# A change to a kernel

A Trainium2 kernel in raw Bass. Each change is traced through the code before it is run; then its result is given, and at the end why.

## The inputs

From the reference program:

~~~python
D_MODEL = 1024
BATCH = 1
SEQ = 256
DEPTH = 1
N_MEM = 256
HEAD_DIM = 64
N_GMLP_GROUPS = 6
N_FOX_HEADS = 6
N_MEM_HEADS = 4
D_GMLP = N_GMLP_GROUPS * HEAD_DIM
D_FOX = N_FOX_HEADS * HEAD_DIM
D_MEMQ = N_MEM_HEADS * HEAD_DIM
D_MIX = D_GMLP + D_FOX + D_MEMQ
D_IN = 2 * D_GMLP + 3 * D_FOX + N_FOX_HEADS + D_MEMQ
CHUNK = 128
Q_BLOCK = 128
D_FF = 4 * D_MODEL
RMS_EPS = 1e-6
NEG_INF = -1e30
DEPTH_2 = 2
N_MIXERS = 2
A_HEADS = 16
A_KV_HEADS = 2
A_HEAD_DIM = 64
WINDOW = 128
BLOCK = 128
NUM_BUCKETS = 32
MAX_DISTANCE = 128
B_HEADS = 16
Q_LORA = 256
KV_LORA = 128
QK_NOPE = 64
QK_ROPE = 32
V_DIM = 64
ROPE_BASE = 10000.0
D_FF_2 = 2816
EPS = 1e-6
NEG = -1e30
N_A_LAYERS = (DEPTH_2 + 1) // 2
N_B_LAYERS = DEPTH_2 // 2
A_IN_COLS = (A_HEADS + 2 * A_KV_HEADS) * A_HEAD_DIM
B_IN_COLS = Q_LORA + KV_LORA + QK_ROPE
_drawn_inputs = setup_inputs
def setup_inputs(seed=0):
    out = dict(first_inputs(seed))
    for name, value in second_inputs(seed + 1).items():
        if name != "x":
            out[name + "_2"] = value
    return out
def setup_inputs(seed=0):
    import zlib
    import numpy as np
    out = dict(_drawn_inputs(seed))
    spreads = {}
    factors = {'norm_mem': 8.0,
     'gmlp_v_norm': 3.056,
     'ffn_norm1_2': 3.314,
     'mix_norm_2': 3.024,
     'ffn_norm2_2': 3.421,
     'a_q_gain_2': 8.0,
     'a_k_gain_2': 8.0,
     'a_sinks_2': 4.31,
     'b_q_norm_2': 8.0,
     'b_kv_norm_2': 5.047,
     'b_q_gain_2': 8.0,
     'b_k_gain_2': 8.0}
    for name, (base, spread) in spreads.items():
        noise = np.random.default_rng([zlib.crc32(name.encode()), seed]).standard_normal(out[name].shape)
        drawn = base * np.exp(spread * noise) if base else spread * noise
        out[name] = __import__('jax').numpy.asarray(drawn.astype(out[name].dtype))
    for name, factor in factors.items():
        out[name] = (out[name] * factor).astype(out[name].dtype)
    return out
~~~

## The kernel

This version passes the check below. Parts that the changes do not touch are left out, as marked.

~~~python
import math
from contextlib import ExitStack
import concourse.bass as bass
from concourse import mybir
F32 = mybir.dt.float32
F32R = mybir.dt.float32r
I32 = mybir.dt.int32
ALU = mybir.AluOpType
ACT = mybir.ActivationFunctionType
AX = mybir.AxisListType
P = 128
TT = 2
TOK = TT * P
D = 1024
KD = D // P
# ... lines 16 to 18 left out
RAW = 6
RING = 3
BLK = 2048
STAGES = ["M1", "F0", "F1", "MA", "F2", "F3", "MB", "F4"]
def build(nc, i, out):
    blocks = []
    first = {}
    def columns(w, c, n):
        return w[:, c:c + n].rearrange("(k p) n -> p k n", p=P)
    M1_TILES = (0, 1, 6, 7, 2, 3, 4, 5)
    def rows_of_two(w, tile):
        return w[tile * P:(tile + 2) * P, :].rearrange("(k p) n -> p k n", p=P)
# ... lines 31 to 37 stand in the diff
    blocks += [columns(i["w_in"][0], c, 256) for c in (768, 1024, 1280, 1926)]
    first["out"] = len(blocks)
    blocks += [rows_of_two(i["w_out"][0], tile) for tile in M1_TILES[::2]]
    first["F0"] = len(blocks)
    for s in range(I0 + 1 if "F0" in STAGES else 0):
        if s < I0:
            blocks.append(columns(i["w_ff1"][0], 256 * s, 256))
# ... lines 45 to 52 left out
        first[stage] = len(blocks)
# ... lines 54 to 80 left out
    gain_sources = [i["norm_mem"], i["norm_pre_mix"], i["norm_pre_ffn"], i["ffn_norm1_2"], i["mix_norm_2"], i["ffn_norm2_2"]]
    GAIN_ROWS = 9 * KD
    gain_at = [KD * place for place in (0, 1, 2, 3, 5, 7, 4, 6, 8)]
    with ExitStack() as ctx:
        def sb(name, shape, dt=F32):
            return ctx.enter_context(nc.sbuf_tensor(name, shape, dt))
        def sem(name):
            return ctx.enter_context(nc.semaphore(name))
# ... lines 89 to 101 left out
        gain_rows = scratch[0:GAIN_ROWS, 0:P]
        gain_col = sb("gain_col", [P, GAIN_ROWS])
        diag = sb("diag", [P, TT, P])
        arena = sb("arena", [P, 10700])
        ident = sb("ident", [P, P])
# ... lines 107 to 109 left out
        rstd = sb("rstd", [P, 64])
# ... lines 111 to 113 left out
        ps = ctx.enter_context(nc.psum_tensor("ps", [P, 8, 512], F32))
        landed = [sem(f"landed{s}") for s in range(RAW)]
        hi_ready = sem("hi_ready")
        lo_ready = sem("lo_ready")
        block_used = sem("block_used")
        post_gain_landed = sem("post_gain_landed")
        gain_landed = sem("gain_landed")
        gain_psum = sem("gain_psum")
        gain_ready = sem("gain_ready")
        mem_landed = [sem(f"mem_landed{t}") for t in range(TT)]
        x_landed = sem("x_landed")
# ... lines 125 to 128 left out
        sumsq_ready = sem("sumsq_ready")
        tokens_scaled = sem("tokens_scaled")
        h_psum = sem("h_psum")
        h_hi_ready = sem("h_hi_ready")
        h_lo_ready = sem("h_lo_ready")
        y_sumsq = sem("y_sumsq")
        norm_rstd = sem("norm_rstd")
# ... lines 136 to 149 left out
            instruction.then_inc(act_step, 1)
            nc.scalar.wait_ge(act_step, chain["act"])
        def pool_then(instruction):
# ... lines 153 to 164 stand in the diff
            return [home(ring, b).rearrange("p (k n) -> p k n", k=shape(b)[0]) for ring in (w_hi, w_lo)]
        def load(b, source=None, turn=0):
            if b >= RAW:
                nc.sync.wait_ge(lo_ready, b - RAW + 1 + RAW * turn)
            source = blocks[b] if source is None else source
            nc.sync.dma_start(raw[:, b % RAW, 0:size(b)].rearrange("p (k n) -> p k n", k=shape(b)[0]), source).then_inc(landed[b % RAW], 16)
            if 0 <= b - STORE_LAG < CHUNKS:
                bias_store(b - STORE_LAG)
        def size(b):
            k, n = shape(b)
            return k * n
# ... lines 176 to 183 stand in the diff
        def split_block(b, turn=0):
            if b >= NB:
                return
            nc.vector.wait_ge(hi_ready, b + 1 + RAW * turn)
            n = size(b)
            nc.vector.tensor_tensor(home(w_lo, b), raw[:, b % RAW, 0:n], home(w_hi, b).bitcast(F32), ALU.subtract).then_inc(lo_ready, 1)
        QUARTERS = 4
        def split_quarter(b, quarter):
# ... lines 192 to 194 left out
            cols = slice(quarter * n, (quarter + 1) * n)
            last = nc.vector.tensor_tensor(home(w_lo, b)[:, cols], raw[:, b % RAW, cols],
                                           home(w_hi, b)[:, cols].bitcast(F32), ALU.subtract)
            if quarter == QUARTERS - 1:
                last.then_inc(lo_ready, 1)
        def keep_busy(bank, count, at=0):
            for _ in range(count):
                nc.tensor.matmul(ps[:, bank, at:at + TOK], ident[:, :], tri[:, 0:TOK], start=True, stop=True, skip_group_check=True)
        def product(to, still, moving, start, stop):
            nc.tensor.matmul(to, still[0], moving[0], start=start, stop=False, skip_group_check=True)
            nc.tensor.matmul(to, still[0], moving[1], start=False, stop=False, skip_group_check=True)
            return nc.tensor.matmul(to, still[1], moving[0], start=False, stop=stop, skip_group_check=True)
        def tokens(k):
            return h_hi[:, k, :], h_lo[:, k, :]
        def features_out(b, to, turn=0, of=tokens):
            nc.tensor.wait_ge(lo_ready, b + 1 + RAW * turn)
            hi, lo = parts(b)
            k_n, cols = shape(b)
# ... lines 213 to 216 left out
            last.then_inc(block_used, 1)
        def wide_features_out(b, bank, turn=0, wait_h=None, amid=None, amid_at=(1, 0)):
            hi, lo = parts(b)
            def of_hi(f, k):
                return nc.tensor.matmul(ps[:, bank + f, :], hi[:, k, f * P:(f + 1) * P], h_both[:, k, :, :].rearrange("p a b -> p (a b)"),
                                        start=wait_h is None and k == 0, stop=wait_h is not None and k == KD - 1, skip_group_check=True)
# ... lines 223 to 252 left out
        def tokens_out_first(b, bank, wait_h):
            nc.tensor.wait_ge(lo_ready, b + 1)
            hi, lo = parts(b)
            cols = shape(b)[1]
            def to(t):
# ... lines 258 to 271 left out
        def tokens_out(b, to, turn=0, h0=0, wait_k=None, half_done=None, before=None, half_count=1, of=tokens):
            nc.tensor.wait_ge(lo_ready, b + 1 + RAW * turn)
            hi, lo = parts(b)
            k_n, cols = shape(b)
# ... lines 276 to 289 left out
        def tokens_half(b, half, bank, wait_h=None):
            nc.tensor.wait_ge(lo_ready, b + 1)
            hi, lo = parts(b)
            k_n, cols = shape(b)
            for t in range(TT):
                for k in range(k_n):
                    h = k_n * half + k
                    if wait_h is not None and t == 0:
                        nc.tensor.wait_ge(h_lo_ready, wait_h + h + 2 - h % 2)
                    last = product(ps[:, bank + t, 0:cols], [part[:, t * P:(t + 1) * P] for part in tokens(h)], (hi[:, k, :], lo[:, k, :]),
                                   h == 0, h == KD - 1)
            last.then_inc(block_used, 1)
        def y_bank(r, t):
            return (6, 0)[t] if STAGES[r][0] == "M" else 4 + 2 * t
        def turned(n, k):
            if n < 2:
                bank, half = k // 2, k % 2
            else:
                bank, half = (2 if n in (2, 5, 8) else 0) + (k if k < 6 else k - 2), k // 6
            return ps[:, bank, half * TOK:(half + 1) * TOK]
        squares = {"h": 0, "y": 0}
        def junk_free():
            if squares["h"]:
                nc.scalar.wait_ge(sumsq_ready, squares["h"])
            if squares["y"]:
                nc.scalar.wait_ge(y_sumsq, squares["y"])
        def tile_squares(n, t, source):
            junk_free()
            squares["h"] += 1
            nc.scalar.activation(junk, source[:, t, :], ACT.Square,
                                 accum_out=sums[:, 2 * n + t:2 * n + t + 1]).then_inc(sumsq_ready, 1)
        def norm_scalar_sums(n, source, ready):
            for t in range(TT):
                ready(nc.scalar, t)
                tile_squares(n, t, source)
        def rsqrt_pool(to, sums_of, count, done, eps=EPS, negate=False):
            n = sums_of.shape[1]
            pool_then(nc.gpsimd.tensor_scalar(to, sums_of, 1.0 / count, eps, ALU.mult, ALU.add))
            last = nc.gpsimd.tensor_tensor(to, to, halves[:, 0:n], ALU.pow)
            if negate:
# ... lines 330 to 361 stand in the diff
        def plain_tensor_turn(n):
            ahead, amid = TURN_IDLE.get(n, (0, 0))
            spare = 2 if n == 2 else 0
            keep_busy(spare, ahead, TOK)
            for t in range(TT):
# ... lines 367 to 369 left out
                for half in range(2):
                    nc.tensor.wait_ge(x_ready, x_halves(n - 2, t, half))
                    for k in range(4 * half, 4 * half + 4):
                        last = nc.tensor.transpose(turned(n, k)[:, t * P:(t + 1) * P], x[:, t, k * P:(k + 1) * P], ident[:, :])
                        if t == TT - 1:
                            last.then_inc(h_psum, 1)
# ... lines 376 to 381 left out
        row = sb("row", [P, TOK])
        y_scale = sb("y_scale", [P, TT])
        row_of_both = row[:, :].unsqueeze(1).to_broadcast([P, 2, TOK])
        def row_vector_diag(n):
            for t in range(TT):
                nc.vector.wait_ge(norm_rstd, 2 * n + t + 1)
# ... lines 388 to 396 left out
        def row_vector_copy(n):
            nc.vector.wait_ge(row_psum, FEED[n] + 1)
            nc.vector.tensor_copy(row[:, :], ps[:, 4, 0:TOK]).then_inc(row_ready, 1)
# ... lines 400 to 409 left out
        def memory_tokens(k):
            return memory_hi[:, k, :], memory_lo[:, k, :]
        def norm_home(n, k):
            return tokens(k) if n else memory_tokens(k)
        def norm_scalar_round(n, ks=range(KD)):
            for k in ks:
                nc.scalar.wait_ge(h_psum, 8 * n + (k + 2 - k % 2 if n < 2 else k + 3 if k in (4, 5) else k + 1))
                if n >= 2 and k >= 6:
                    nc.scalar.wait_ge(h_lo_ready, 8 * n + k - 1)
                nc.scalar.activation(norm_home(n, k)[0], turned(n, k), ACT.Copy, scale=norm_gain(n, k)).then_inc(h_hi_ready, 1)
        def norm_vector_split(n, ks=range(KD)):
            for k in ks:
                nc.vector.wait_ge(h_hi_ready, 8 * n + (k + 2 - k % 2 if n < 2 else k + 1))
                home_hi, home_lo = norm_home(n, k)
                nc.vector.scalar_tensor_tensor(home_lo, turned(n, k), norm_gain(n, k), home_hi.bitcast(F32),
                                               ALU.mult, ALU.subtract).then_inc(h_lo_ready, 1)
# ... lines 426 to 434 left out
        def add_scaled(r, scale):
            for t in range(TT):
                for half in range(2):
# ... lines 438 to 441 left out
                    cols = slice(512 * half, 512 * half + 512)
# ... lines 443 to 472 left out
        def first_normed_vector():
            def with_gain(t, half):
# ... lines 475 to 477 left out
                cols = slice(512 * half, 512 * half + 512)
                nc.vector.tensor_tensor(xn[:, t, cols], ps[:, y_bank(0, t) + half, :], post_gain[:, cols], ALU.mult).then_inc(xn_ready, 1)
            nc.vector.wait_ge(post_gain_landed, 16)
            for t in range(TT):
# ... lines 482 to 485 left out
                for half in range(2):
                    cols = slice(512 * half, 512 * half + 512)
# ... lines 488 to 496 left out
        def add_normed_vector(r, m):
            nc.vector.wait_ge(post_gain_landed, 16 * (m + 1))
            for t in range(TT):
# ... lines 500 to 504 left out
                for half in range(2):
                    cols = slice(512 * half, 512 * half + 512)
                    nc.vector.scalar_tensor_tensor(x[:, t, cols], xn[:, t, cols], rstd[:, c:c + 1], x[:, t, cols],
                                                   ALU.mult, ALU.add).then_inc(x_ready, 1)
        def carve(at, *dims):
            n = 1
            for d in dims:
                n *= d
            ap = arena[:, at:at + n]
            if len(dims) == 2:
                ap = ap.rearrange("p (a b) -> p a b", a=dims[0])
            elif len(dims) == 3:
                ap = ap.rearrange("p (a b c) -> p a b c", a=dims[0], b=dims[1])
            return ap
# ... lines 519 to 534 left out
        class Head:
# ... lines 536 to 544 left out
            def weights(self, t):
                at = t * P if self.causal else t * TOK
# ... lines 547 to 586 left out
        def attention_tensor(heads, between=None, after=None, begun=0, idle={}, idle_bank=None):
# ... lines 588 to 600 left out
        def out_rows(r, b, tile, t, begin, end):
            nc.tensor.wait_ge(lo_ready, b + 1)
            hi, lo = parts(b)
            still = h_hi[:, tile, t * P:(t + 1) * P], h_lo[:, tile, t * P:(t + 1) * P]
            for half in range(2):
                cols = slice(half * 512, (half + 1) * 512)
# ... lines 607 to 610 left out
        def exp_scalar(h):
# ... lines 612 to 616 left out
            if h.sink is not None and e % 2:
                nc.scalar.wait_ge(sink_in_ready, (e - E_A) // 2 + 1)
                both = slice(e % 4 - 1, e % 4 + 1)
                last = nc.scalar.activation(sink_e[:, both, :], sink_e[:, both, :], ACT.Exp)
            last.then_inc(exp_ready, 1)
        def sinks_pool(pair):
            e = pair[0].e
            nc.gpsimd.wait_ge(negmax_ready, e + 2)
            both, h = slice(e % 4, e % 4 + 2), e - E_A
# ... lines 626 to 637 left out
        def attention_scalar(heads, between=None):
# ... lines 639 to 663 left out
        def prob_vector(pair):
            e = pair[0].e
            both = slice(e % 4, e % 4 + 2)
# ... lines 667 to 679 left out
        def attention_vector(heads, between=None, behind=None):
            pairs = pairs_of(heads)
            for n in range(len(pairs) + 4):
# ... lines 683 to 690 left out
                    out_vector(pairs[n - 4][1])
                if 1 <= n <= len(pairs):
# ... lines 693 to 705 stand in the diff
        first_decay = carve(6924, H1, P)
        decay = act[:, :, :].rearrange("p a b -> p (a b)").rearrange("p (h c) -> p h c", h=H1)
        decays = nc.dram_tensor("decays", (H1, TOK), F32, kind="Internal").ap()
# ... lines 709 to 711 left out
        nct = arena[0:6, 7692:7948]
        vgain = carve(7948, 384)
        bs = arena[0:6, 8332:8460]
# ... lines 715 to 717 left out
        bf = small[:, 90:96]
        g1 = [act[:, :, :].rearrange("p a b -> p (a b)")[:, 768 * n:768 * n + 768].rearrange("p (t c) -> p t c", t=TT) for n in range(2)]
        small_landed = sem("small_landed")
        ws_ready = sem("ws_ready")
        proj_out = sem("proj_out")
# ... lines 723 to 734 left out
        mixed_psum = sem("mixed_psum")
        oa_ready = sem("oa_ready")
        oa_psum = sem("oa_psum")
# ... lines 738 to 748 stand in the diff
                        lambda s: fv[:, s, h * HD:(h + 1) * HD], lambda t: decay[:, h, :] if t else first_decay[:, h, :],
                        lambda t: -0.125, 3 + h // 2, r, prob_whole, wait_vector=(lambda: nc.vector.wait_ge(decay_ready, 1)) if h == 0 else None)
        def head_mem(h):
            r = (h % 2) * HD
            return Head(h, lambda t: mq[r:r + HD, h // 2, t * P:(t + 1) * P], lambda n: km[r:r + HD, h // 2, 0:n],
                        lambda s: vm[:, s, h * HD:(h + 1) * HD], lambda t: causal[:, 0:2 * P],
                        lambda t: -0.125, 6 + h // 2, r, prob_whole, causal=False)
        heads_m1 = [head_mem(h) for h in range(HM)] + [head_fox(h) for h in range(H1)]
        NBK, AH = 32, 16
# ... lines 758 to 761 left out
        table, table_below = arena[:, 9868:9996], arena[:, 9996:10124]
        table_hi, table_lo = act_lo[:, 0, 0:P], act_lo[:, 0, P:2 * P]
        edges = keep[:, 532:534]
# ... lines 765 to 775 left out
        table_landed = sem("table_landed")
# ... lines 777 to 785 left out
        def apart_pool():
            nc.gpsimd.wait_ge(window_landed, 64)
            nc.gpsimd.tensor_tensor(apart, window[:, 0:191], window[:, 127:128].to_broadcast([P, 191]), ALU.subtract).then_inc(apart_ready, 1)
# ... lines 789 to 799 left out
        def bias_tensor(c):
# ... lines 801 to 803 left out
            for half in range(2):
                to, marks = ps[:, 2 * (c % 2) + half, :], hot[c % 2][:, half * 512:(half + 1) * 512]
# ... lines 806 to 851 left out
        E_A = len(heads_m1)
# ... lines 853 to 925 left out
        def head_b(h):
# ... lines 927 to 930 left out
            at = h % 2 * TOK
# ... lines 932 to 992 left out
        hidden_ready = {st: sem(f"hidden_ready_{st}") for st in ("F0", "F1", "F2", "F3", "F4")}
# ... lines 994 to 1003 left out
        def second_product(st, b, s, buf, begin, end, turn=0, per=0):
# ... lines 1005 to 1007 left out
            for f, t in ((0, 0), (1, 0), (0, 1), (1, 1)) if end else ((0, 0), (0, 1), (1, 0), (1, 1)):
                c = f * TOK + t * P
                still = act_hi[:, buf, c:c + P], act_lo[:, buf, c:c + P]
                for half in range(2):
                    cols = slice(half * 512, (half + 1) * 512)
# ... lines 1013 to 1017 left out
        def round_hidden(st, s, buf, down_block, turn=0, per=0):
# ... lines 1019 to 1022 left out
        def split_hidden(st, s, buf, turn=0, per=0):
# ... lines 1024 to 1032 left out
        def relu_tensor(s, turn=0):
# ... lines 1034 to 1069 left out
        def relu_scalar(s, turn=0):
# ... lines 1071 to 1078 left out
        def relu_vector(s, turn=0):
# ... lines 1080 to 1109 left out
        def relu_load(s, turn=0):
# ... lines 1111 to 1130 left out
        def swiglu_load(st, s, turn=0):
# ... lines 1132 to 1138 left out
        def swiglu_tensor(st, n, s, turn=0):
# ... lines 1140 to 1149 left out
        def swiglu_scalar(st, s, turn=0):
# ... lines 1151 to 1157 left out
        def swiglu_vector(st, s, turn=0):
# ... lines 1159 to 1166 left out
            nc.vector.wait_ge(block_used, b_upper(st, s) + 1 + RAW * turn)
# ... lines 1168 to 1187 left out
        def _(pool):
# ... lines 1189 to 1195 left out
            pool_then(nc.gpsimd.memset(causal[:, :], 0.0))
            nc.gpsimd.affine_select(out=causal[:, 2 * P:3 * P], in_=causal[:, 2 * P:3 * P], compare_op=ALU.is_ge, fill=NEG,
                                    base=0, pattern=[[-1, P]], channel_multiplier=1).then_inc(tables_ready, 1)
# ... lines 1199 to 1206 stand in the diff
            pool.wait_ge(small_landed, 64)
            nc.gpsimd.affine_select(out=ws, in_=ws, compare_op=ALU.is_ge, fill=0.0,
                                    base=0, pattern=[[0, G], [-1, P]], channel_multiplier=1).then_inc(ws_ready, 1)
# ... lines 1210 to 1214 left out
            nc.gpsimd.dma_start(decay.rearrange("p h c -> p (h c)"),
                                decays.rearrange("h c -> (h c)").unsqueeze(0).to_broadcast([P, H1 * TOK])).then_inc(decay_landed, 16)
# ... lines 1217 to 1219 left out
            nc.gpsimd.affine_select(out=decay[:, :, P:TOK], in_=decay[:, :, P:TOK], compare_op=ALU.is_ge, fill=NEG,
                                    base=0, pattern=[[0, H1], [-1, P]], channel_multiplier=1).then_inc(decay_ready, 1)
# ... lines 1222 to 1228 left out
            if "MA" in STAGES:
                pool.wait_ge(x_ready, 4)
                nc.gpsimd.dma_start(sinks, i["a_sinks_2"][0:1, :].to_broadcast([P, AH])).then_inc(a_small, 16)
# ... lines 1232 to 1255 left out
            if "MB" in STAGES:
# ... lines 1257 to 1261 left out
                nc.gpsimd.dma_start(c_gain[:, 0:256], i["b_q_norm_2"].to_broadcast([P, 256])).then_inc(b_small, 16)
                nc.gpsimd.dma_start(c_gain[:, 256:384], i["b_kv_norm_2"].to_broadcast([P, P])).then_inc(b_small, 16)
# ... lines 1264 to 1287 left out
            if "F4" in STAGES:
                norm_pool(8)
        @block.sync
        def _(sp):
            for t in range(TT):
# ... lines 1293 to 1328 stand in the diff
            if "F0" in STAGES:
                relu_steps(sp, relu_load)
                load(b_down(I0 - 1))
                sp.wait_ge(x_ready, 4)
                sp.dma_start(post_gain[:, :], i["norm_post_ffn"].to_broadcast([P, D])).then_inc(post_gain_landed, 16)
            if "F1" in STAGES:
                swiglu_steps(sp, "F1", swiglu_load)
# ... lines 1336 to 1347 left out
            if "F4" in STAGES:
                swiglu_steps(sp, "F4", swiglu_load)
                load(b_lower("F4", I1 - 1))
            for t in range(TT):
                for half in range(2):
                    cols = slice(512 * half, 512 * half + 512)
                    sp.wait_ge(x_ready, x_halves(len(STAGES) - 1, t, half))
                    sp.dma_start(out[t * P:(t + 1) * P, cols], x[:, t, cols]).then_inc(out_landed, 16)
# ... lines 1356 to 1392 stand in the diff
            bias_scalar(0)
            gelu_scalar(0)
            round_block(9)
            scalar.wait_ge(v_gelu, 1)
            nc.scalar.activation(g1[0], uv[:, :, 384:768], ACT.Square, scale=0.5).then_inc(v_squared, 1)
            project_out(3)
            round_block(10)
# ... lines 1400 to 1419 left out
            nc.scalar.activation(nct, ps[0:6, 7, 0:256], ACT.Copy, scale=-8.0).then_inc(nct_ready, 1)
            project_out(8)
            scalar.wait_ge(ws_psum, 1)
            nc.scalar.copy(ws_t[:, 0:4, :], ps[:, 5, :].rearrange("p (g t) -> p g t", g=4)).then_inc(ws_t_ready, 1)
            nc.scalar.copy(ws_t[:, 4:6, :], ps[:, 6, 0:256].rearrange("p (g t) -> p g t", g=2)).then_inc(ws_t_ready, 1)
            nc.scalar.copy(bs_t, ps[:, 6, 256:262]).then_inc(ws_t_ready, 1)
            bias_scalar(7)
            round_block(first["out"] + 2)
            def gated_round(n):
                if n == 3:
                    scalar.wait_ge(oa_psum, 1)
                    nc.scalar.activation(h_hi[:, 0:2, :], ps[:, 6, :].rearrange("p (k t) -> p k t", k=2), ACT.Copy, scale=0.5).then_inc(oa_hi, 1)
# ... lines 1432 to 1457 left out
            if "MA" in STAGES:
                norm_scalar(4, 2, late_block("F1"))
                def turned_a(p):
# ... lines 1461 to 1464 left out
                    to = qt_a[:, 2 * p - 2:2 * p, :] if p else kt_a[:, :, :]
                    nc.scalar.activation(to, ps[:, A_TURN_BANK[p], :].rearrange("p (k t) -> p k t", k=2), ACT.Copy,
                                         scale=q_col if p else k_col).then_inc(a_turned_out, 1)
                def squares_a(p):
                    if p >= 2:
                        scalar.wait_ge(a_sums, p - 1)
                    for t in range(TT):
                        last = nc.scalar.activation(sq_a[:, p % 2, 256 * t:256 * t + 256], ps[:, a_bank(p), 256 * t:256 * t + 256], ACT.Square,
                                                    scale=token_scale(4, t))
                    last.then_inc(a_squares, 1)
                for p in range(5):
                    b = first["a_in"] + p
                    scalar.wait_ge(block_used, b + 1)
                    to = qa[:, :, 256 * p - 256:256 * p] if p else kva
# ... lines 1479 to 1505 left out
            if "MB" in STAGES:
# ... lines 1507 to 1532 left out
                for t in range(TT):
                    if t:
                        scalar.wait_ge(block_used, up + 1)
# ... lines 1536 to 1539 left out
                    if t == 0:
                        nc.scalar.copy(kvb[:, t, 1024:2048], bank[:, 1024:2048]).then_inc(up_scalar, 1)
                        scalar.wait_ge(c_turned, 2)
                        nc.scalar.copy(lq_hi, ps[:, 7, :].rearrange("p (k t) -> p k t", k=2)).then_inc(c_hi, 1)
                        nc.scalar.copy(kvb[:, t, 0:1024], bank[:, 0:1024]).then_inc(up_scalar, 1)
                    else:
                        nc.scalar.copy(kvb[:, t, :], bank).then_inc(up_scalar, 1)
                for t in range(TT):
                    if t:
                        scalar.wait_ge(block_used, up + 2)
# ... lines 1550 to 1552 left out
                    nc.scalar.copy(qb[:, t, 0:1024], bank).then_inc(up_scalar, 1)
                    nc.scalar.activation(q_sq[t][:, 0:1024], bank, ACT.Square).then_inc(q_squares, 1)
                scalar.wait_ge(block_used, up + 3)
                nc.scalar.copy(qb[:, :, 1024:1536], ps[:, 0:2, :]).then_inc(up_scalar, 1)
# ... lines 1557 to 1562 left out
                def next_pair(n):
                    turned_queries_scalar(n + 1)
                    if n in (8, 9):
                        round_block(up + n - 4)
                    if n == 10:
                        round_block(first["b_out"] + 3)
                attention_scalar(heads_b, next_pair)
                for b in range(first["b_out"] + 1, first["b_out"] + 3):
                    round_block(b + 3)
            if "F4" in STAGES:
# ... lines 1573 to 1591 stand in the diff
                return nc.vector.scalar_tensor_tensor(gelu_of(n), g1[n], 1.0, gelu_of(n), ALU.add, ALU.mult)
            v = gelu_of(0)
            def v_sums():
# ... lines 1595 to 1598 left out
            def v_normed():
                vector.wait_ge(v_rstd, 1)
                for t in range(TT):
                    of = v[:, t, :].rearrange("p (g d) -> p g d", g=G)
                    last = nc.vector.scalar_tensor_tensor(of, of, 0.5, rsv[:, t * G:(t + 1) * G].unsqueeze(2).to_broadcast([P, G, HD]),
                                                          ALU.mult, ALU.mult)
                dve_then(last)
                vector.wait_ge(small_landed, 64)
                for t in range(TT):
                    last = nc.vector.tensor_tensor(v[:, t, :], v[:, t, :], vgain, ALU.mult)
# ... lines 1609 to 1615 stand in the diff
                nc.vector.tensor_scalar(gmin, gz, 0.0, None, ALU.min)
                nc.vector.scalar_tensor_tensor(gaz, gz, -1.0, gz, ALU.mult, ALU.min).then_inc(gate_in, 1)
            vector.wait_ge(table_landed, 144)
            places_vector()
            nc.vector.tensor_tensor(table, table, table_below, ALU.subtract).then_inc(table_ready, 1)
            norm_vector_split(1)
            vector.wait_ge(table_hi_ready, 1)
            nc.vector.tensor_tensor(table_lo, table, table_hi.bitcast(F32), ALU.subtract).then_inc(table_ready, 1)
# ... lines 1624 to 1815 left out
        def _(tensor):
            tensor.wait_ge(tables_ready, 1)
# ... lines 1818 to 1853 stand in the diff
                    tensor.wait_ge(proj_out, PROJ_FREE[p])
                if p in PROJ_HALVES:
                    for half in halves_now:
# ... lines 1857 to 1865 stand in the diff
            bias_tensor(1)
            project(4, (0,))
            bias_tensor(2)
            project(4, (1,))
            bias_tensor(3)
            project(5)
            bias_tensor(4)
            project(6)
            bias_tensor(5)
            project(7)
            bias_tensor(6)
            tensor.wait_ge(lf_ready, 1)
            nc.tensor.matmul(ps[0:6, 7, 0:TOK], lf[:, 0, :], tri[:, P:3 * P], start=True, stop=False, skip_group_check=True)
# ... lines 1879 to 1891 stand in the diff
                    tensor.wait_ge(ws_t_ready, 3)
                    tensor.wait_ge(nct_ready, 1)
                    for t in range(TT):
                        for g in range(G):
                            last = nc.tensor.matmul(ps[:, 6 + t, g * HD:(g + 1) * HD], ws_t[:, g, :], uv[:, t, 384 + g * HD:384 + (g + 1) * HD],
# ... lines 1897 to 1909 left out
            def early_rows_m1(n):
# ... lines 1911 to 1914 left out
                if n == 5:
                    tensor.wait_ge(negmax_ready, E_A)
                    out_m1(0, 1)
                    out_m1(1, 1).then_inc(block_used, 1)
# ... lines 1919 to 1924 left out
            out_m1(7, 1).then_inc(block_used, 1)
# ... lines 1926 to 1956 left out
            if "MA" in STAGES:
                plain_tensor_turn(4)
                def turn_a(p):
# ... lines 1960 to 1962 left out
                    for k in range(2):
                        for t in range(TT):
                            c = k * P
                            source = qa[:, t, 256 * (p - 1) + c:256 * (p - 1) + c + P] if p else kd[:, t, c:c + P]
# ... lines 1967 to 2007 left out
            if "MB" in STAGES:
# ... lines 2009 to 2019 left out
                hi, lo = parts(b)
# ... lines 2021 to 2035 left out
                def keys_values(t, c):
                    hi, lo = parts(up)
                    cols = slice(512 * c, 512 * c + 512)
# ... lines 2039 to 2104 left out
~~~

## The check

Each version is built for the chip and then run in the instruction-level simulator with its race detector on. The run must end, and the outputs must be finite and agree with the reference within bounds. A version can fail by a data race, a semaphore race, a deadlock, NaN or inf, wrong values, a read of memory that it has not written, or a refusal by the build. The simulator fills memory that was never written with NaN and refuses most reads of bytes that still belong to an earlier tile. The race detector takes semaphore waits and drains, with what follows from them, as order. Queue order serves between TensorE's matmuls and transposes, except in the row-tile case below; on another engine it does not order a compute instruction's write after an earlier compute instruction's read, whatever the distance. It also counts as data races, when nothing orders them, two engines on one PSUM bank and 32-partition quadrant, reads included; two matmuls from different row tiles of one tiling mode into one bank and quadrant; and two Pool instructions in which different Q7 cores both read or both write the same 16 partitions, the cores being counted from each operand's start partition. A wait on an engine's compute instruction covers its earlier compute instructions. Most reads of SBUF or PSUM bytes last written under another tensor's name are refused, padding included.

## Change 1, to the kernel above

~~~diff
--- before.py
+++ after.py
@@ -31,7 +31,7 @@
     FF0, FF = 4096, 2816
     I0, I1 = FF0 // 256, FF // 256
     first["kv"] = len(blocks)
-    blocks += [columns(i["w_mem_kv"][0][half * 512:(half + 1) * 512, :], c, 256) for c in (0, 256) for half in range(2)]
+    blocks += [columns(i["w_mem_kv"][0][quarter * 256:(quarter + 1) * 256, :], 0, 512) for quarter in range(4)]
     first["in"] = len(blocks)
     for c, n in ((384, 384), (0, 384), (1536, 390)):
         blocks += [columns(i["w_in"][0][half * 512:(half + 1) * 512, :], c, n) for half in range(2)]
@@ -153,12 +153,12 @@
             chain["pool"] += 1
             instruction.then_inc(pool_step, 1)
             nc.gpsimd.wait_ge(pool_step, chain["pool"])
-        FIRST_HALVES = 4
+        FIRST_QUARTERS = 4
         def home(ring, b):
             k, n = blocks[b].shape[1], blocks[b].shape[2]
-            if b < FIRST_HALVES:
+            if b < FIRST_QUARTERS:
                 return ring[:, b // 2, b % 2 * BLK // 2:b % 2 * BLK // 2 + k * n]
-            return ring[:, (b - FIRST_HALVES) % RING, 0:k * n]
+            return ring[:, (b - FIRST_QUARTERS) % RING, 0:k * n]
         def shape(b):
             return blocks[b].shape[1], blocks[b].shape[2]
         def parts(b):
@@ -176,8 +176,8 @@
         def round_block(b, turn=0):
             if b >= NB:
                 return
-            if b >= FIRST_HALVES:
-                nc.scalar.wait_ge(block_used, max(b - RING + 1, min(2 * (b - FIRST_HALVES + 1), FIRST_HALVES)) + RAW * turn)
+            if b >= FIRST_QUARTERS:
+                nc.scalar.wait_ge(block_used, max(b - RING + 1, min(2 * (b - FIRST_QUARTERS + 1), FIRST_QUARTERS)) + RAW * turn)
             nc.scalar.wait_ge(landed[b % RAW], 16 * (b // RAW + 1) + 16 * turn)
             n = size(b)
             nc.scalar.copy(home(w_hi, b), raw[:, b % RAW, 0:n]).then_inc(hi_ready, 1)
@@ -330,32 +330,27 @@
                 pool_then(last)
                 last = nc.gpsimd.tensor_scalar(to, to, -1.0, None, ALU.mult)
             last.then_inc(done, 1)
+        def norm_place(n):
+            return {0: 2, 1: 0}.get(n, 2 * n)
         def norm_pool(n):
             for t in range(TT):
                 c = 2 * n + t
-                nc.gpsimd.wait_ge(sumsq_ready, c + 1)
+                nc.gpsimd.wait_ge(sumsq_ready, norm_place(n) + t + 1)
                 rsqrt_pool(rstd[:, c:c + 1], sums[:, c:c + 1], D, norm_rstd)
         def add_normed_pool(m):
             for t in range(TT):
                 c = 32 + 2 * m + t
                 nc.gpsimd.wait_ge(y_sumsq, 2 + 2 * m + t + 1)
                 rsqrt_pool(rstd[:, c:c + 1], sums[:, c + 2:c + 3], D, y_rstd)
-        def norm_vector_scale(n, to, source):
+        def scale_x_vector():
             for t in range(TT):
-                c = 2 * n + t
-                nc.vector.wait_ge(norm_rstd, c + 1)
-                if t == 0 and n:
-                    nc.vector.wait_ge(h_psum, 8 * n)
-                nc.vector.tensor_scalar(to[:, t, :], source[:, t, :], rstd[:, c:c + 1], None, ALU.mult).then_inc(tokens_scaled, 1)
-        def norm_tensor_turn(n, source, between=None):
-            for t in range(TT):
-                nc.tensor.wait_ge(tokens_scaled, 2 * n + t + 1)
-                for k in range(KD):
-                    last = nc.tensor.transpose(turned(n, k)[:, t * P:(t + 1) * P], source[:, t, k * P:(k + 1) * P], ident[:, :])
-                    if t == TT - 1:
-                        last.then_inc(h_psum, 1)
-                if between and t == 0:
-                    between()
+                nc.vector.wait_ge(norm_rstd, norm_place(1) + t + 1)
+                nc.vector.tensor_scalar(x_scaled[:, t, :], x[:, t, :], rstd[:, 2 + t:3 + t], None, ALU.mult).then_inc(tokens_scaled, 1)
+        def tile_tensor_turn(n, t, source):
+            for k in range(KD):
+                last = nc.tensor.transpose(turned(n, k)[:, t * P:(t + 1) * P], source[:, t, k * P:(k + 1) * P], ident[:, :])
+                if t == TT - 1:
+                    last.then_inc(h_psum, 1)
         def x_halves(r, t, half):
             return 4 * r + 2 * t + half + 1
         TURN_IDLE = {2: (0, 3), 3: (1, 2)}
@@ -693,13 +688,15 @@
                     prob_vector(pairs[n - 1])
         G, H1, HM = 6, 6, 4
         mem = carve(0, TT, D)
-        x_scaled = carve(0, TT, D)
+        x_scaled = carve(2048, TT, D)
         uv = carve(0, TT, 768)
         fqk = carve(1536, 6, TOK)
         fv = carve(3072, TT, 390)
         mq = carve(3852, 2, TOK)
         km = carve(4364, 2, TOK)
         vm = carve(4876, TT, 256)
+        km_rows = carve(0, TT, 256)
+        k_turned = sem("k_turned")
         ws = carve(5388, G, P)
         oa = carve(5388, TT, 384)
         ws_t = carve(6156, G, P)
@@ -738,11 +735,11 @@
         oa_hi = sem("oa_hi")
         oa_lo = sem("oa_lo")
         I_V, I_U, I_FV, I_FQK, I_MQ = (first["in"] + n for n in (0, 2, 4, 6, 9))
-        PROJ = [(km, first["kv"], 4, True), (vm, first["kv"] + 2, 5, False), (uv[:, :, 384:768], I_V, 6, False),
+        PROJ = [None, None, (uv[:, :, 384:768], I_V, 6, False),
                 (uv[:, :, 0:384], I_U, 4, False), (fv, I_FV, 6, False), (fqk[:, 0:2, :], I_FQK, 4, True),
                 (fqk[:, 2:4, :], I_FQK + 1, 5, True), (fqk[:, 4:6, :], I_FQK + 2, 6, True), (mq, I_MQ, 4, True)]
         PROJ_HALVES = (2, 3, 4)
-        PROJ_FREE = {4: 3, 5: 4, 6: 4, 7: 5, 8: 6}
+        PROJ_FREE = {4: 4, 5: 5, 6: 5, 7: 6, 8: 7}
         def head_fox(h):
             r = (h % 2) * HD
             return Head(HM + h, lambda t: fqk[r:r + HD, h // 2, t * P:(t + 1) * P], lambda n: fqk[r:r + HD, 3 + h // 2, 0:n],
@@ -1199,8 +1196,8 @@
             pool_then(nc.gpsimd.memset(halves[:, :], -0.5))
             nc.gpsimd.memset(window, 0).then_inc(marks_zero, 1)
             nc.gpsimd.memset(arena[:, 9868:10124], 0.0).then_inc(marks_zero, 1)
+            norm_pool(1)
             norm_pool(0)
-            norm_pool(1)
             nc.gpsimd.memset(neg[:, :], NEG).then_inc(neg_ready, 1)
             pool.wait_ge(gain_psum, 1)
             apart_pool()
@@ -1293,36 +1290,34 @@
                 sp.dma_start(mem[:, t, :], i["mem"][0][t * P:(t + 1) * P, :]).then_inc(mem_landed[t], 16)
             load(0)
             load(1)
-            row = 0
-            for source in gain_sources:
-                n = source.shape[0] * KD
-                sp.dma_start(gain_rows[row:row + n, :], source.rearrange("a (k p) -> (a k) p", p=P)).then_inc(gain_landed, 16)
-                row += n
             load(2)
+            sp.dma_start(x[:, :, :], i["x"][0].rearrange("(t p) d -> p t d", p=P)).then_inc(x_landed, 16)
             load(3)
-            sp.dma_start(x[:, :, :], i["x"][0].rearrange("(t p) d -> p t d", p=P)).then_inc(x_landed, 16)
             load(4)
+            load(5)
             sp.wait_ge(marks_zero, 2)
-            for g in range(4):
-                sp.dma_start(table[g * NBK:(g + 1) * NBK, g * AH:(g + 1) * AH], i["rel_bias_2"]).then_inc(table_landed, 16)
-                sp.dma_start(table_below[g * NBK + 1:(g + 1) * NBK, g * AH:(g + 1) * AH], i["rel_bias_2"][0:NBK - 1, :]).then_inc(table_landed, 16)
-            sp.dma_start(edges, i["bucket_edges"]).then_inc(table_landed, 16)
             for g in range(4):
                 skip = max(0, 127 - 64 * g)
                 n = 191 - skip
                 s0 = 64 * g - 127 + skip
                 sp.dma_start(window[g * NBK:(g + 1) * NBK, skip:191],
                              i["positions_2"][0:1, s0:s0 + n].to_broadcast([NBK, n])).then_inc(window_landed, 16)
+            sp.dma_start(edges, i["bucket_edges"]).then_inc(table_landed, 16)
+            load(6)
+            for g in range(4):
+                sp.dma_start(table[g * NBK:(g + 1) * NBK, g * AH:(g + 1) * AH], i["rel_bias_2"]).then_inc(table_landed, 16)
+                sp.dma_start(table_below[g * NBK + 1:(g + 1) * NBK, g * AH:(g + 1) * AH], i["rel_bias_2"][0:NBK - 1, :]).then_inc(table_landed, 16)
+            load(7)
+            sp.dma_start(ws, i["gmlp_w_s"][0].rearrange("g t s -> t g s")).then_inc(small_landed, 16)
+            sp.dma_start(bs, i["gmlp_b_s"][0]).then_inc(small_landed, 16)
+            sp.dma_start(bf, i["b_forget"][0:1, :].to_broadcast([P, H1])).then_inc(small_landed, 16)
+            sp.dma_start(vgain, i["gmlp_v_norm"][0:1, :].to_broadcast([P, 384])).then_inc(small_landed, 16)
+            load(8)
             sp.dma_start(pos_i, i["positions_2"].rearrange("a (t p) -> p (a t)", p=P), allow_slow_non_contiguous=True).then_inc(pos_landed, 16)
             sp.dma_start(freq, i["rope_freq"].to_broadcast([P, 16])).then_inc(pos_landed, 16)
             sp.dma_start(gq, i["b_q_gain_2"][0:1, :].to_broadcast([P, QK])).then_inc(pos_landed, 16)
             sp.dma_start(gk, i["b_k_gain_2"][0:1, :].to_broadcast([P, QK])).then_inc(pos_landed, 16)
-            load(5)
-            sp.dma_start(ws, i["gmlp_w_s"][0].rearrange("g t s -> t g s")).then_inc(small_landed, 16)
-            sp.dma_start(bs, i["gmlp_b_s"][0]).then_inc(small_landed, 16)
-            sp.dma_start(bf, i["b_forget"][0:1, :].to_broadcast([P, H1])).then_inc(small_landed, 16)
-            sp.dma_start(vgain, i["gmlp_v_norm"][0:1, :].to_broadcast([P, 384])).then_inc(small_landed, 16)
-            for b in range(6, first["F0"]):
+            for b in range(9, first["F0"]):
                 load(b)
                 if b == first["F0"] - 1:
                     sp.dma_start(post_gain[:, :], i["norm_post_mix"].to_broadcast([P, D])).then_inc(post_gain_landed, 16)
@@ -1356,37 +1351,53 @@
             sp.wait_ge(out_landed, 64)
         @block.scalar
         def _(scalar):
-            norm_scalar_sums(0, mem, lambda e, t: e.wait_ge(mem_landed[t], 16))
-            round_block(0)
+            row = 0
+            for source in gain_sources:
+                n = source.shape[0] * KD
+                scalar.dma_start(gain_rows[row:row + n, :], source.rearrange("a (k p) -> (a k) p", p=P)).then_inc(gain_landed, 16)
+                row += n
             scalar.wait_ge(gain_psum, 1)
             nc.scalar.copy(gain_col[:, :], ps[:, 7, 0:GAIN_ROWS]).then_inc(gain_ready, 1)
             scalar.wait_ge(gain_ready, 1)
-            norm_scalar_round(0, range(KD // 2))
+            norm_scalar_round(0, range(0, 2))
+            round_block(0)
+            norm_scalar_round(0, range(2, 4))
             round_block(1)
-            norm_scalar_round(0, range(KD // 2, KD))
+            norm_scalar_round(0, range(4, KD))
             round_block(2)
+            norm_scalar_sums(1, x, lambda e, t: e.wait_ge(x_landed, 16))
             round_block(3)
-            norm_scalar_sums(1, x, lambda e, t: e.wait_ge(x_landed, 16))
+            norm_scalar_sums(0, mem, lambda e, t: e.wait_ge(mem_landed[t], 16))
+            def memory_out(t):
+                scalar.wait_ge(block_used, 4)
+                scalar.wait_ge(norm_rstd, norm_place(0) + TT)
+                both = arena[:, 256 * t:256 * t + 2 * 4876].rearrange("p (a c) -> p a c", a=2)[:, :, 0:256]
+                nc.scalar.activation(both, ps[:, 4 + t, :].rearrange("p (a c) -> p a c", a=2), ACT.Copy,
+                                     scale=rstd[:, t:t + 1]).then_inc(proj_out, 1)
+            def memory_keys_out():
+                scalar.wait_ge(k_turned, 1)
+                nc.scalar.copy(km, ps[:, 5, :].rearrange("p (k t) -> p k t", k=2)).then_inc(proj_out, 1)
             def gelu_scalar(n):
                 scalar.wait_ge(gelu_in, n + 1)
                 nc.scalar.activation(g1[n], g1[n], ACT.Tanh, scale=0.7978845608028654).then_inc(gelu_tanh, 1)
             def project_out(p):
                 to, b, bank, _ = PROJ[p]
                 halves_of = p in PROJ_HALVES
-                scalar.wait_ge(block_used, b + (2 if halves_of or p < 2 else 1))
+                scalar.wait_ge(block_used, b + (2 if halves_of else 1))
                 n = to.shape[2]
                 source = ps[:, bank:bank + 2, 0:n] if halves_of else ps[:, bank, :].rearrange("p (a b) -> p a b", a=2)[:, :, 0:n]
                 if p in (2, 3):
                     nc.scalar.activation(g1[p - 2], source, ACT.Square, scale=math.sqrt(0.044715))
                 nc.scalar.copy(to, source).then_inc(proj_out, 1)
             round_block(4)
-            project_out(0)
             norm_scalar_round(1)
+            round_block(5)
+            memory_out(0)
+            memory_out(1)
             scalar.wait_ge(table_ready, 1)
             nc.scalar.copy(table_hi, table).then_inc(table_hi_ready, 1)
-            round_block(5)
-            project_out(1)
             round_block(6)
+            memory_keys_out()
             round_block(7)
             project_out(2)
             round_block(8)
@@ -1573,19 +1584,19 @@
                 ffn_scalar("F4", 8, 7, first["b_out"] + 6)
         @block.vector
         def _(vector):
-            norm_vector_scale(0, mem, mem)
+            norm_vector_split(0, range(0, 2))
             split_block(0)
-            norm_vector_split(0, range(KD // 2))
+            norm_vector_split(0, range(2, 4))
             split_block(1)
-            norm_vector_split(0, range(KD // 2, KD))
+            norm_vector_split(0, range(4, KD))
             split_block(2)
+            scale_x_vector()
             split_block(3)
-            norm_vector_scale(1, x_scaled, x)
             split_block(4)
             def gelu_of(n):
                 return (uv[:, :, 384:768], uv[:, :, 0:384])[n]
             def gelu_begin(n):
-                vector.wait_ge(proj_out, 3 + n)
+                vector.wait_ge(proj_out, 4 + n)
                 nc.vector.scalar_tensor_tensor(g1[n], g1[n], 1.0, gelu_of(n), ALU.add, ALU.mult).then_inc(gelu_in, 1)
             def gelu_end(n):
                 vector.wait_ge(gelu_tanh, n + 1)
@@ -1609,7 +1620,7 @@
                 last.then_inc(v_ready, 1)
             def gate_inputs():
                 vector.wait_ge(small_landed, 64)
-                vector.wait_ge(proj_out, 5)
+                vector.wait_ge(proj_out, 6)
                 for t in range(TT):
                     last = nc.vector.tensor_tensor(gz[:, t, :], fv[:, t, 384:390], bf, ALU.add)
                 dve_then(last)
@@ -1818,36 +1829,28 @@
             def turn_gains():
                 tensor.wait_ge(gain_landed, 16 * len(gain_sources))
                 nc.tensor.transpose(ps[:, 7, 0:GAIN_ROWS], gain_rows[:, :], ident[0:GAIN_ROWS, 0:GAIN_ROWS]).then_inc(gain_psum, 1)
-            norm_tensor_turn(0, mem, turn_gains)
-            def memory_keys():
-                for half in range(2):
-                    b = first["kv"] + half
-                    tensor.wait_ge(lo_ready, b + 1)
-                    hi, lo = parts(b)
-                    for f in range(2):
-                        cols = slice(f * P, (f + 1) * P)
-                        for k in range(KD // 2):
-                            at = half * KD // 2 + k
-                            if f == 0:
-                                tensor.wait_ge(h_lo_ready, at + 1)
-                            last = product(ps[:, 4, f * TOK:(f + 1) * TOK], (hi[:, k, cols], lo[:, k, cols]), memory_tokens(at),
-                                           (half, f, k) == (0, 0, 0), at == KD - 1)
+            for t in range(TT):
+                tensor.wait_ge(mem_landed[t], 16)
+                tile_tensor_turn(0, t, mem)
+            turn_gains()
+            def memory_products(quarter, t):
+                b = first["kv"] + quarter
+                hi, lo = parts(b)
+                tensor.wait_ge(lo_ready, b + 1)
+                for k in range(2):
+                    at = 2 * quarter + k
+                    if t == 0:
+                        tensor.wait_ge(h_lo_ready, at + 1)
+                    last = product(ps[:, 4 + t, :], [part[:, t * P:(t + 1) * P] for part in memory_tokens(at)],
+                                   (hi[:, k, :], lo[:, k, :]), at == 0, at == KD - 1)
+                if t == TT - 1:
                     last.then_inc(block_used, 1)
-            def memory_values():
-                for t in range(TT):
-                    if t:
-                        norm_tensor_turn(1, x_scaled)
-                    for half in range(2):
-                        b = first["kv"] + 2 + half
-                        if t == 0:
-                            tensor.wait_ge(lo_ready, b + 1)
-                        hi, lo = parts(b)
-                        for k in range(KD // 2):
-                            at = half * KD // 2 + k
-                            last = product(ps[:, 5, t * TOK:(t + 1) * TOK], [part[:, t * P:(t + 1) * P] for part in memory_tokens(at)],
-                                           (hi[:, k, :], lo[:, k, :]), at == 0, at == KD - 1)
-                        if t:
-                            last.then_inc(block_used, 1)
+            def memory_keys_turn():
+                tensor.wait_ge(proj_out, TT)
+                for k in range(2):
+                    for t in range(TT):
+                        last = nc.tensor.transpose(ps[:, 5, k * TOK + t * P:k * TOK + (t + 1) * P], km_rows[:, t, k * P:(k + 1) * P], ident[:, :])
+                last.then_inc(k_turned, 1)
             def project(p, halves_now=(0, 1)):
                 _, b, bank, features = PROJ[p]
                 if p in PROJ_FREE and halves_now[0] == 0:
@@ -1857,9 +1860,16 @@
                         tokens_half(b + half, half, bank, wait_h=8 if p == 2 and half == 0 else None)
                 elif features:
                     features_out(b, lambda f: ps[:, bank, f * TOK:(f + 1) * TOK])
-            memory_keys()
-            memory_values()
-            project(2)
+            for quarter in range(4):
+                for t in range(TT):
+                    memory_products(quarter, t)
+                    if quarter > 1 and t == 0:
+                        x_tile = quarter - 2
+                        tensor.wait_ge(tokens_scaled, x_tile + 1)
+                        tile_tensor_turn(1, x_tile, x_scaled)
+            project(2, (0,))
+            memory_keys_turn()
+            project(2, (1,))
             tensor.wait_ge(table_ready, 2)
             bias_tensor(0)
             project(3)
@@ -1879,13 +1889,13 @@
             nc.tensor.matmul(ps[0:6, 7, 0:TOK], lf[:, 1, :], tri[:, 0:2 * P], start=False, stop=True, skip_group_check=True).then_inc(ct_psum, 1)
             project(8)
             tensor.wait_ge(ws_ready, 1)
-            tensor.wait_ge(proj_out, 8)
+            tensor.wait_ge(proj_out, 9)
             for g in range(G):
                 nc.tensor.transpose(ps[:, 5 + g // 4, g % 4 * P:(g % 4 + 1) * P], ws[:, g, :], ident[:, :])
             nc.tensor.transpose(ps[:, 6, 256:262], bs, ident[0:6, 0:6]).then_inc(ws_psum, 1)
             bias_tensor(7)
             tensor.wait_ge(bias_out, CHUNKS - 1)
-            tensor.wait_ge(proj_out, 9)
+            tensor.wait_ge(proj_out, 10)
             def gated_turn(n):
                 if n == 0:
                     tensor.wait_ge(v_ready, 1)
~~~

### Trace

1. Inventory.
- `blocks`: kv becomes four row quarters, 256 rows × 512 columns, shape [128, 2, 512].
- `FIRST_HALVES` is renamed.
- `norm_place`: x sums take counts 1–2, mem sums 3–4, of `sumsq_ready` and `norm_rstd`; `scale_x_vector` and `tile_tensor_turn` are new.
- `x_scaled` moves to arena 2048; `km_rows` at 0 and `k_turned` are new.
- `PROJ` loses entries 0 and 1; `PROJ_FREE` values rise by one.
- Pool swaps its norms; sync reorders loads.
- Scalar issues the gain DMAs and gains `memory_out` and `memory_keys_out`.
- Vector reorders; `proj_out` waits rise by one.
- Tensor turns raw mem, runs `memory_products` into banks 4 and 5, then `memory_keys_turn` into bank 5.

2. Blocks. 2·512 = 1024 = `BLK // 2`, so `home` keeps blocks 0,1 in slot 0 and 2,3 in slot 1. `round_block(4)` waits `block_used` max(2, min(2,4)) = 2. `round_block(5)` waits 4. Each slot is free before reuse.

3. Norm counts. Scalar squares x first (`sumsq_ready` 1,2), then mem (3,4). Pool runs `norm_pool(1)` with waits 1,2, then `norm_pool(0)` with waits 3,4. `scale_x_vector` waits `norm_rstd` 1,2; `memory_out` waits 2 + 2 = 4. `sums` and `rstd` keep column 2n+t. Values stay right: rstd is per token and is applied to the token-major product.

4. Can x's turn overwrite banks 0–3 while norm 0 still reads them? At quarter 2 the tensor has waited for `h_lo_ready` only up to 6, yet the turn of x tile 0 touches k = 6 and 7. It also waits `tokens_scaled` 1, and `scale_x_vector` follows `norm_vector_split(0, range(4, KD))` on Vector. That wait covers the earlier Vector reads, and Vector had waited `h_hi_ready` 8, covering Scalar's. Closed. Norm 0 itself works in pairs of one bank: k = 0 waits `h_psum` 2, and Vector waits `h_hi_ready` 2.

5. Arena. mem is 0–2048 and `x_scaled` 2048–4096. `memory_out(0)` writes 0–256 and 4876–5132; t = 1 writes 256–512 and 5132–5388. The slice ends at 256 + 9752 = 10008, below 10700. It overwrites mem: tensor reads precede `block_used` 4, and Scalar's squares are covered by `norm_rstd` 4 through Pool's `sumsq_ready` 4. `km_rows` is later overwritten by uv in `project_out(2)`, which waits `block_used` 6, raised after the key transposes. `fqk` and `fv` land on `x_scaled` only after later blocks are used. Closed.

6. Deadlock trial. The gain DMAs depend on no other engine. Sync's `load(6)`, `load(7)`, `load(8)` need `lo_ready` 1, 2, 3, which need blocks 0–2 only. Vector waits `table_landed` 144 (nine DMAs) after `split_block(4)`; the table DMAs follow `load(6)`. Scalar's `round_block(4)` needs quarters 0 and 1. Tensor waits `proj_out` 2 after `project(2, (0,))`; Scalar raises it after `round_block(5)`. No cycle in the printed lines.

7. `proj_out` numbers: 1 and 2 from `memory_out`, 3 from the keys, 4 from p = 2, 5 from p = 3, 6 from p = 4. `gelu_begin` waits 4+n, the gates 6, the tensor 9 and 10. `PROJ_FREE` 4:4, 5:5, 6:5, 7:6, 8:7 name the right earlier users. Entry 3 is absent, so `project(3)` has no `proj_out` wait.

8. Is bank 5 free when `project(3)` starts? `I_U` is first["in"] + 2 = 6. `tokens_half(6, 0, 4)` waits `lo_ready` 7 and writes `ps[:, 4 + t, 0:384]`, so t = 1 writes bank 5. The last reader of bank 5 is now `nc.scalar.copy(km, ps[:, 5, :]...)` in `memory_keys_out`. `lo_ready` 7 comes from `split_block(6)`, which waits `hi_ready` 7, raised by `round_block(6)`. Scalar's order is `round_block(6)`, `memory_keys_out()`, `round_block(7)`. The copy comes after the increment, so `lo_ready` 7 does not cover it. Before the change the last reader, `project_out(1)`, came before `round_block(6)` and that same chain covered it.

9. Do other tensor waits cover the copy? `proj_out` ≥ 2 covers Scalar's compute only through the two `memory_out` copies. `project(2, (1,))` waits `lo_ready` 6, from `round_block(5)`. `table_ready` 2 follows `table_hi_ready`, issued before `round_block(6)`. The copy raises `proj_out` to 3, and no printed tensor wait before `project(3)` asks for 3. `bias_tensor(0)` uses banks 0 and 1; its waits and Vector's lines after `table_lo` are left out. A hidden dependence of these on `proj_out` ≥ 3, such as `gelu_begin(0)` placed ahead of `split_block(6)`, would close this. `k_turned` runs the other way, from tensor to Scalar. Half 1 waits `lo_ready` 8, which covers the copy, but half 0 has already written bank 5.

10. The conflict covers all four quadrants: a Scalar read against a TensorE write in one bank. The Trainium skill's PSUM page says such pairs are not arbitrated and raise a collision, and that guards must be by bank and quadrant.

11. Other new operands: `memory_out` reads PSUM and writes SBUF on ScalarE with a per-partition scale; the transposes write fp32 into PSUM; Pool touches only SBUF. All legal. Bank 7, with the gains, is read before `gain_ready`, and norm 0 and thus `project(2)` follow that.

12. Weighing: counts, arena reuse and progress hold. The unclosed place is bank 5 between `memory_keys_out` and the first half of `project(3)`, ordered only if an omitted line does it. The forecast is a data race reported on that PSUM bank.

Verdict before the run: it fails with a data race (chance of passing: 32 in 100).

### Result

The version failed with a data race.

~~~text
PsumBankConflict: PSUM bank conflict (core 0): PE WRITE(ps) and the earlier Activation READ(ps) both use PSUM bank 5, partitions 0-31, and nothing orders them: the earlier instruction is Activation instruction #38 and engine PE is only synchronized with Activation instructions through #37.
Prior Instruction I-1031 : ACT TensorCopy wait:S[k_turned]>=1 out=[dt.float32@arena_set+4364:[[10700, 128], [1, 512]]] in=[dt.float32@ps_set+2560:[[4096, 128], [1, 512]]]  update:S[proj_out]++1
Current Instruction I-4405 :  PE Matmult out=[dt.float32@ps_set+2560:[[4096, 128], [1, 384]]] in=[dt.float32r@w_hi_set+4096:[[6144, 128], [1, 384]], dt.float32r@h_both_set+128:[[4096, 128], [1, 128]]] start_tensor_calc=True stop_tensor_calc=False tile_size=(128, 128) tile_position=(0, 0) 
  Fi
~~~

## Trying a fix

Steps 8 and 9 found it: Activation #38 is the `km` copy of `memory_keys_out`, PE's write (384 columns, bank 5) is `project(3)`, and PE is synchronized only through #37. `project(3)` must first wait for `proj_out` 3, which `PROJ_FREE` lacks.

~~~diff
--- before.py
+++ after.py
@@ -740,5 +740,5 @@
                 (fqk[:, 2:4, :], I_FQK + 1, 5, True), (fqk[:, 4:6, :], I_FQK + 2, 6, True), (mq, I_MQ, 4, True)]
         PROJ_HALVES = (2, 3, 4)
-        PROJ_FREE = {4: 4, 5: 5, 6: 5, 7: 6, 8: 7}
+        PROJ_FREE = {3: 3, 4: 4, 5: 5, 6: 5, 7: 6, 8: 7}
         def head_fox(h):
             r = (h % 2) * HD
~~~

`project(3)` now waits for `proj_out` 3 before its first half, so the `km` copy has finished reading bank 5. That copy needs only `k_turned` and earlier Scalar work, all issued before `project(3)`, so no cycle arises. The other entries already name the right users of their banks. The remaining risk is a later fault hidden behind this one, such as a count in left-out lines; that seems unlikely. Chance of passing: 82 in 100.

The patched version passed the check.

The passing run confirms that `3: 3` orders the `km` copy before `project(3)` and that no further fault shows in the simulator; the patched version was not run on a chip. The patch cures the fault. It gives up a possible overlap of that copy with the t = 0 matmuls into bank 4. Another place would be `memory_keys_out()` ahead of `round_block(6)`, which was not tried.

## Why change 1 failed

In one bank and quadrant, the next TensorE writer must be ordered after the last ScalarE read, and a count raised earlier on Scalar does not cover that read. The Trainium skill's PSUM page gives the rule: such a pair, on one bank and quadrant at once, is not arbitrated and raises `PSUM_COLLISION`. A chip is exposed to harm whenever the two overlap. Before the change, `project_out(1)` stood ahead of `round_block(6)`, so `lo_ready` 7 covered it.

The trace in hindsight. The forecast was right, and by the true cause. Step 8 decided it, and its reading of the Scalar order holds.

Step 6 is loose. "Need blocks 0–2 only" is right as to blocks for `load(6)` to `load(8)`, but Vector issues norm 0's splits among and ahead of those block splits, so the counts also need mem and the gains. Neither depends on `load(6)` to `load(8)`, so the step's conclusion stands.

Step 9 left a doubt over omitted lines of `bias_tensor(0)` and Vector. The message settles that none of them ordered the pair. The other sections left out of the print remain unexamined, but the patched version passed.

To carry over. When a new PSUM reader is placed after the instruction whose semaphore chain used to cover the last read of that bank and quadrant, check that the next TensorE writer there is ordered after the new read: by the reader's own count, by the count of a later compute instruction or drain of its engine, or by a chain that starts from either.
